# A change to a kernel

A Trainium2 kernel in raw Bass. Each change is traced through the code before it is run; then its result is given, and at the end why.

## The inputs

From the reference program:

~~~python
D_MODEL = 1024
BATCH = 1
SEQ = 256
DEPTH = 1
DIFF_HEADS = D_MODEL // 256
DIFF_QK_DIM = 64
DIFF_V_DIM = 2 * DIFF_QK_DIM
DIFF_WIDTH = DIFF_HEADS * DIFF_V_DIM
MOBA_HEADS = D_MODEL // 128
MOBA_HEAD_DIM = 64
MOBA_WIDTH = MOBA_HEADS * MOBA_HEAD_DIM
MOBA_BLOCK = 256
MOBA_TOPK = 3
MIX_WIDTH = DIFF_WIDTH + MOBA_WIDTH
Q_BLOCK = 128
DIFF_QK_COLS = DIFF_HEADS * 2 * DIFF_QK_DIM
IN_COLS = 2 * DIFF_QK_COLS + DIFF_WIDTH + 3 * MOBA_WIDTH
REL_BUCKETS = 32
REL_MAX_DIST = 128
N_BIAS_COLS = 2 * DIFF_HEADS + MOBA_HEADS
PEER_HEADS = 8
PEER_NKEYS = 128
PEER_N_EXPERTS = PEER_NKEYS * PEER_NKEYS
PEER_KEY_DIM = 128
PEER_TOPK = 16
PEER_CHUNK = 128
NORM_EPS = 1e-6
NEG_INF = -1e30
kernel_name = 'hymba_diffattn_moba_peer_block'
_drawn_inputs = setup_inputs
def setup_inputs(seed: int = 0) -> dict:
    key = jax.random.key(seed)
    ks = jax.random.split(key, 18)
    D = D_MODEL
    f32 = jnp.float32
    nrm = lambda k, shape, s: jax.random.normal(k, shape, f32) * s
    return {
        'x': nrm(ks[0], (BATCH, SEQ, D), 1.0),
        'c': nrm(ks[1], (BATCH, D), 1.0),
        'rel_bias': nrm(ks[2], (REL_BUCKETS, N_BIAS_COLS), 0.5),
        'w_ada': nrm(ks[3], (DEPTH, D, 6 * D), D ** -0.5),
        'b_ada': nrm(ks[4], (DEPTH, 6 * D), 0.02),
        'norm1_g': 1.0 + nrm(ks[5], (DEPTH, D), 0.05),
        'w_in': nrm(ks[6], (DEPTH, D, IN_COLS), D ** -0.5),
        'diff_lambda': nrm(ks[7], (DEPTH, 4, DIFF_QK_DIM), 0.1),
        'diff_subln_g': 1.0 + nrm(ks[8], (DEPTH, DIFF_V_DIM), 0.05),
        'w_out': nrm(ks[9], (DEPTH, MIX_WIDTH, D), MIX_WIDTH ** -0.5),
        'norm2_g': 1.0 + nrm(ks[10], (DEPTH, D), 0.05),
        'peer_wq': nrm(ks[11], (DEPTH, D, PEER_HEADS * 2 * PEER_KEY_DIM), D ** -0.5),
        'peer_keys': nrm(ks[12], (DEPTH, PEER_HEADS, 2, PEER_NKEYS, PEER_KEY_DIM), PEER_KEY_DIM ** -0.5),
        'peer_u': nrm(ks[13], (DEPTH, PEER_N_EXPERTS, D), D ** -0.5),
        'peer_v': nrm(ks[14], (DEPTH, PEER_N_EXPERTS, D), PEER_HEADS ** -0.5),
        'final_g': 1.0 + nrm(ks[15], (D,), 0.05),
    }
def setup_inputs(seed=0):
    import zlib
    import numpy as np
    out = dict(_drawn_inputs(seed))
    spreads = {}
    factors = {}
    for name, (base, spread) in spreads.items():
        noise = np.random.default_rng([zlib.crc32(name.encode()), seed]).standard_normal(out[name].shape)
        drawn = base * np.exp(spread * noise) if base else spread * noise
        out[name] = __import__('jax').numpy.asarray(drawn.astype(out[name].dtype))
    for name, factor in factors.items():
        out[name] = (out[name] * factor).astype(out[name].dtype)
    return out
~~~

## The kernel

This version passes the check below. Parts that the changes do not touch are left out, as marked.

~~~python
from contextlib import ExitStack
import concourse.bass as bass
from concourse import mybir
P = 128
D = 1024
SEQ = 256
DC = D // P
TT = SEQ // P
DIFF_HEADS = 4
MOBA_HEADS = 8
DH = 64
GW = 256
MAPS = 2 * DIFF_HEADS + MOBA_HEADS
PAIRS = MAPS // 2
UNITS = TT * PAIRS
REL_BUCKETS = 32
HEADS = 8
TOPK = 16
HK = HEADS * TOPK
KEYS = 128
LISTS = 2 * HEADS
BLOCKS = 128
STREAM = 2 * BLOCKS
RAW = 5
# ... lines 25 to 31 stand in the diff
GATE_AT = 52
GT = 4
# ... lines 34 to 38 left out
EPS = 1e-6
MASKED = -1e30
LAMBDA_INIT = 0.8 - 0.6
QK_SCALE = DH ** -0.5
TABLE = P - 1 + SEQ
LOG_BUCKETS = [16, 19, 21, 24, 27, 31, 35, 40, 46, 52, 59, 67, 77, 87, 99, 113]
PIECE = DC * D
ALU = mybir.AluOpType
ACT = mybir.ActivationFunctionType
AX = mybir.AxisListType
# ... lines 49 to 56 left out
def hybrid_peer_layer(nc, x, c_col, c_row, rel_t, w_mod, w_gate, cols, b_row, lam, final_g,
                      w_in, w_out, wq, keys_t, u_t, v_b, out):
    base = (nc.sbuf_base + 31) // 32 * 32
    with ExitStack() as ctx:
        ctx.enter_context(nc.sbuf_tensor("arena", [P, 52900], F32))
        def at(name, word, shape, dt=F32):
            return nc.alloc_sbuf_tensor_at(name, shape, dt, offset=base + 4 * word)
        def sem(name):
            return ctx.enter_context(nc.semaphore(name))
        R = [0, PIECE, 2 * PIECE, 3 * PIECE, 4 * PIECE]
        RAW0, X0, M0, G20, S0 = 40960, 45056, 47104, 51200, 52224
        act = at("act", 0, [P, BLOCKS, SEQ])
# ... lines 69 to 83 stand in the diff
        probT = at("probT", R[1] + 6144, [P, 2, 4, P])
        g1b = at("g1b", R[1] + 7168, [P, D])
        qk = at("qk", R[3], [P, 2 * PAIRS, SEQ])
        nat = at("nat", R[3] + 4096, [P, TT, D])
        acc = at("acc", R[3] + 6144, [P, D])
        crow = at("crow", R[3] + 7168, [P, D])
# ... lines 90 to 99 left out
        part = at("part", R[2] + 1280, [P, 2, HEADS, TOPK])
# ... lines 101 to 107 left out
        h2r = at("h2r", R[4] + 4096, [P, 2, DC, SEQ], F32R)
# ... lines 109 to 111 left out
        acc_g2 = at("acc_g2", RAW0, [P, D])
# ... lines 113 to 117 left out
        diag = at("diag", RAW0 + 1536, [P, TT, P])
        hT = at("hT", RAW0 + 2048, [P, DC, SEQ])
        xs = at("xs", X0, [P, TT, D])
        bias = at("bias", M0, [P, MAPS, SEQ])
        diff_out = at("diff_out", M0, [P, TT, 512])
        head_junk = at("head_junk", M0 + 1024, [P, TT * DIFF_HEADS, P])
        keys = at("keys", M0 + 2048, [P, LISTS, KEYS])
# ... lines 125 to 134 left out
        ident = at("ident", S0, [P, P])
# ... lines 136 to 148 left out
        bcol = small_cols[:, 0:4 * DC].rearrange("p (n c) -> p n c", n=4)
# ... lines 150 to 152 left out
        a2 = sm("a2", [P, 2, DC])
        sq = sm("sq", [P, 3, TT])
        rstd = sm("rstd", [P, 3, TT])
        sq_cols = sm("sq_cols", [P, TT, D // GW])
# ... lines 157 to 168 left out
        banks = ctx.enter_context(nc.psum_tensor("banks", [P, 8, 512], F32))
        bank = [banks[:, n, :] for n in range(8)]
        scratch = nc.dram_tensor("bias_table", [MAPS, TABLE], F32, kind="Internal")
        c_in, small_in, lam_sem, rel_in, g1row_in, g2row_in, fin_in = map(
            sem, ("c_in", "small_in", "lam_sem", "rel_in", "g1row_in", "g2row_in", "fin_in"))
        x_in = [sem(f"x_in{t}") for t in range(TT)]
        shift_in = [sem(f"shift_in{c}") for c in range(DC)]
# ... lines 176 to 182 stand in the diff
        bias_in = [sem(f"bias_in{n}") for n in range(2)]
        const_ready, ones_ready, pool_step = map(sem, ("const_ready", "ones_ready", "pool_step"))
# ... lines 185 to 191 stand in the diff
        rstd_ready, xn_ready = map(sem, ("rstd_ready", "xn_ready"))
        xT_ready, hT_ready, h_high, h_split, proj_out = map(
            sem, ("xT_ready", "hT_ready", "h_high", "h_split", "proj_out"))
        group_high, group_low, out_low, query_low, group_done = map(
            sem, ("group_high", "group_low", "out_low", "query_low", "group_done"))
        scores_ready, logits_ready, max_ready, exp_done, attn_ready = map(
            sem, ("scores_ready", "logits_ready", "max_ready", "exp_done", "attn_ready"))
        pT_ready, pT_out, pv_done, pv_out, head_sq, nat_ready = map(
            sem, ("pT_ready", "pT_out", "pv_done", "pv_out", "head_sq", "nat_ready"))
        mixT_ready, mix_high, mix_split, x1_ready = map(sem, ("mixT_ready", "mix_high", "mix_split", "x1_ready"))
        x2T_ready, h2T_even, h2T_odd, h2_high, h2_split = map(
            sem, ("x2T_ready", "h2T_even", "h2T_odd", "h2_high", "h2_split"))
# ... lines 204 to 210 left out
        wh_ready, wl_ready, peer_ready, x2_ready, final_ready = map(
            sem, ("wh_ready", "wl_ready", "peer_ready", "x2_ready", "final_ready"))
        block = ctx.enter_context(nc.Block())
        GROUPS = [(n, col) for n in ("win0", "win1a", "win1b", "win2", "wo", "wq0", "wq1")
                  for col in range(0, wide_of[n], GW)]
# ... lines 216 to 247 stand in the diff
            return GT * min(max(n - GATE_AT, 0), NG)
# ... lines 249 to 255 left out
        def _(sp):
            def load(name, dst, src):
                sp.dma_start(dst[:, :, :], src).then_inc(loaded[name], 16)
# ... lines 259 to 284 left out
            sp.wait_ge(sc1_ready, DC)
            load("win1b", full["win1b"], w_in[1][:, :, D // 2:D])
            sp.wait_ge(table_out, 16)
# ... lines 288 to 310 stand in the diff
            sp.wait_ge(h2_split, DC // 2)
            for n in range(STREAM):
                if n >= RAW:
                    sp.wait_ge(block_used, n - RAW + 1)
                sp.dma_start(raw[n % RAW][:, :], u_t[n] if n < BLOCKS else v_b[n - BLOCKS]
                             ).then_inc(raw_full[n % RAW], 16)
            sp.wait_ge(wl_ready, BLOCKS)
# ... lines 318 to 324 left out
        def _(pool):
# ... lines 326 to 334 left out
            half = REL_BUCKETS // 2
            nc.gpsimd.tensor_copy(table[:, P - 1:P - 1 + half], rel[:, 0:half]).then_inc(table_built, 1)
            for n, lo in enumerate(LOG_BUCKETS):
                hi = (LOG_BUCKETS + [SEQ])[n + 1]
                nc.gpsimd.tensor_copy(table[:, P - 1 + lo:P - 1 + hi],
                                      rel[:, half + n:half + n + 1].broadcast_to([MAPS, hi - lo])
# ... lines 341 to 358 stand in the diff
                                            high_slot(w)[:, :, e * P:(e + 1) * P].bitcast(F32), ALU.subtract
                                            ).then_inc(group_low, 1)
# ... lines 361 to 365 left out
        def _(sc):
# ... lines 367 to 377 left out
            nc.scalar.activation(rstd[:, 0, :], sq[:, 0, :], ACT.Sqrt).then_inc(rooted, 1)
            sc.wait_ge(rstd_ready, 1)
            sc.wait_ge(squared, 1)
            nc.scalar.activation(nat[:, 0, :], xs[:, 0, :], ACT.Copy, scale=rstd[:, 0, 0:1]).then_inc(xn_ready, 1)
# ... lines 382 to 391 stand in the diff
                c = 2 * b
                sc.wait_ge(mod_ready, nth)
                n, col = place(c)
# ... lines 395 to 399 left out
                nc.scalar.activation(dst[:, 0, c:c + 2, :], hT[:, c:c + 2, :], ACT.Copy).then_inc(done, 1)
# ... lines 401 to 407 stand in the diff
                        sc.wait_ge(table_out, 16)
                    nc.scalar.activation(v[:, :, n:n + GW], src.rearrange("p (t n) -> p t n", t=TT), ACT.Copy
                                         ).then_inc(proj_out, 1)
                else:
                    n += PAIRS if kind == "k" else 0
                    nc.scalar.activation(qk[:, n:n + 2, :].rearrange("p a s -> p (a s)"), src, ACT.Copy,
                                         scale=QK_SCALE if kind == "q" else 1.0).then_inc(proj_out, 1)
            def exps(a):
                nk = (unit(a)[1] + 1) * P
                sc.wait_ge(max_ready, a + 1)
                if a >= 2:
                    sc.wait_ge(pT_ready, a - 1)
                for m in range(2):
                    nc.scalar.activation(prob[:, a % 2, m, 0:nk], logit[:, a % 2, m, 0:nk], ACT.Exp,
                                         bias=nmax[:, a, m:m + 1], accum_out=psum_[:, a, m:m + 1]
                                         ).then_inc(exp_done, 1)
            def pT_copy(a):
# ... lines 425 to 429 left out
                nc.scalar.activation(probT[:, a % 2, 0:n, :].rearrange("p n q -> p (n q)"),
                                     bank[pT_bank(a)][:, 0:n * P], ACT.Copy).then_inc(pT_out, 1)
            for c in range(DC):
                n, col = x_place(c)
                sc.wait_ge(mod_ready, c + 1)
# ... lines 435 to 464 stand in the diff
                    nc.scalar.activation(diff_out[:, :, :], banks[:, 6:8, :], ACT.Copy).then_inc(pv_out, 1)
                if a == UNITS - 2:
                    sc.wait_ge(var_ready, 2)
                    nc.scalar.activation(hrs[:, :], hsq[:, :], ACT.Sqrt).then_inc(rooted, 1)
# ... lines 469 to 559 left out
        def _(pe):
            def to_columns(src, done, chunks, place, scaled=False):
                for c in chunks:
                    for t in range(TT):
                        b, col = place(c)
                        dst, here = bank[b][:, col + t * P:col + (t + 1) * P], src[:, t, c * P:(c + 1) * P]
                        if scaled:
                            last = nc.tensor.matmul(dst, here, diag[:, t, :], start=True, stop=True)
                        else:
                            last = nc.tensor.transpose(dst, here, ident[:, :])
# ... lines 570 to 616 stand in the diff
                        if g == 0 and e == 0 and c % 2 == 0:
# ... lines 618 to 622 left out
                for e in range(2):
                    out, here = bank[4 + g][:, e * GW:(e + 1) * GW], slice(e * P, (e + 1) * P)
                    for c in range(DC):
# ... lines 626 to 654 stand in the diff
            for c in range(DC):
                if c in (2, 4):
# ... lines 657 to 670 stand in the diff
                                            qk[rows, PAIRS + j, 0:nk], start=True, stop=True)
                last.then_inc(scores_ready, 1)
            def transposes(a):
                moba, t, _ = unit(a)
                if moba:
# ... lines 676 to 687 stand in the diff
                        last = nc.tensor.transpose(bank[pT_bank(a)][:, n * P:(n + 1) * P],
                                                   prob[:, a % 2, m, kb * P:(kb + 1) * P], ident[:, :])
                last.then_inc(pT_ready, 1)
# ... lines 691 to 699 stand in the diff
                for m in range(1 + moba):
                    w, c0 = (DH, (2 * j + m) * DH) if moba else (P, j * P)
                    v0 = 512 * moba + c0
                    for kb in range(t + 1):
# ... lines 704 to 727 stand in the diff
            weigh(UNITS - 1)
# ... lines 729 to 736 left out
            to_columns(nat, x2T_ready, range(DC), place_h2)
# ... lines 738 to 746 stand in the diff
            pe.wait_ge(loaded["keys"], 16)
# ... lines 748 to 817 left out
            for n in range(BLOCKS):
                if n == TURN_AT:
                    pe.wait_ge(chosen_ready, 1)
                    for t in range(TT):
                        for k in range(3):
                            last = nc.tensor.transpose(bank[6 + t][:, k * P:(k + 1) * P], chosen[:, t, k, :],
                                                       ident[:, :])
                        last.then_inc(cT_ready, 1)
                if 0 <= n - GATE_AT < NG:
                    gates(n - GATE_AT)
                u_block(n)
            pe.wait_ge(rows_read, 3)
            pe.wait_ge(s_out, TT * LISTS // 4)
            for j in range(BLOCKS):
                v_block(j)
        @block.vector
        def _(ve):
            steps = [0]
            ada_steps = [0]
            def link(ins):
                steps[0] += 1
                ins.then_inc(v_step, 1)
                ve.wait_ge(v_step, steps[0])
            def add_chunk(dst, w, c, done=None):
                if c == 0:
                    ins = nc.vector.tensor_scalar(dst[:, :], w[:, 0, :], cact[:, 0:1], None, ALU.mult)
                else:
                    ve.wait_ge(ada_step, ada_steps[0])
                    ins = nc.vector.scalar_tensor_tensor(out=dst[:, :], in0=w[:, c, :], scalar=cact[:, c:c + 1],
                                                         in1=dst[:, :], op0=ALU.mult, op1=ALU.add)
                if c < DC - 1:
                    ins.then_inc(ada_step, 1)
                    ada_steps[0] += 1
                else:
                    ins.then_inc(done, 1)
            def mod_chunk(w, a, kind, col, c):
# ... lines 854 to 880 stand in the diff
            def odd_chunk(a, b, nth, place, src_ready, odd):
                c = 2 * b + 1
                ve.wait_ge(mod_ready, nth)
                n, col = place(c)
# ... lines 885 to 887 left out
            def rest(dst, b, high, done):
                two = slice(2 * b, 2 * b + 2)
                ve.wait_ge(high, b + 1)
                nc.vector.tensor_tensor(dst[:, 1, two, :], hT[:, two, :], dst[:, 0, two, :].bitcast(F32),
                                        ALU.subtract).then_inc(done, 1)
# ... lines 893 to 916 left out
            for n in range(2):
                nc.vector.tensor_tensor_reduce(out=lam_t[:, n, :], in0=lam_in[:, 2 * n * DH:(2 * n + 1) * DH],
                                               in1=lam_in[:, (2 * n + 1) * DH:(2 * n + 2) * DH], scale=1.0,
                                               scalar=0.0, op0=ALU.mult, op1=ALU.add,
# ... lines 921 to 929 stand in the diff
            nc.vector.tensor_scalar(sub08[:, :], sub, 1.0 - LAMBDA_INIT, None, ALU.mult)
            def logits(a):
                moba, t, j = unit(a)
                nk = (t + 1) * P
                m0 = 2 * (j + DIFF_HEADS * moba)
                b0 = score_banks(a)[0]
                ve.wait_ge(scores_ready, a + 1)
                if a >= 2:
                    ve.wait_ge(exp_done, 2 * (a - 1))
                if a == 8:
                    ve.wait_ge(bias_in[1], 16)
                nc.vector.tensor_tensor(logit[:, a % 2, :, 0:nk], banks[:, b0:b0 + 2, 0:nk],
                                        bias[:, m0:m0 + 2, 0:nk][:, :, ::-1], ALU.add).then_inc(logits_ready, 1)
                ve.wait_ge(logits_ready, a + 1)
                nc.vector.tensor_reduce(nmax[:, a, :], logit[:, a % 2, :, 0:nk], AX.X, ALU.max,
                                        negate=True).then_inc(max_ready, 1)
            def combine(a):
                _, t, j = unit(a)
                nk = (t + 1) * P
                ve.wait_ge(exp_done, 2 * (a + 1))
                link(nc.vector.reciprocal(rsum[:, a, :], psum_[:, a, :]))
                link(nc.vector.tensor_scalar(rlam[:, a:a + 1], rsum[:, a, 1:2], neglam[:, 0:1], None, ALU.mult))
                link(nc.vector.tensor_scalar(prob[:, a % 2, 1, 0:nk], prob[:, a % 2, 1, 0:nk], rlam[:, a:a + 1],
                                             None, ALU.mult))
# ... lines 954 to 991 stand in the diff
                        nc.vector.tensor_tensor(nat[:, t, 0:512].rearrange("p (h d) -> p h d", d=P),
# ... lines 993 to 1015 left out
                                            ALU.subtract).then_inc(mix_split, 1)
# ... lines 1017 to 1023 stand in the diff
                cols = slice(g * GW, (g + 1) * GW)
                ve.wait_ge(group_done, WO + g + 1)
                link(nc.vector.tensor_tensor(nat[:, :, cols], bank[4 + g].rearrange("p (t n) -> p t n", t=TT),
                                             spread(g1b[:, cols], 1, TT), ALU.mult))
                nc.vector.tensor_tensor(xs[:, :, cols], xs[:, :, cols], nat[:, :, cols], ALU.add
# ... lines 1029 to 1045 stand in the diff
            nc.vector.tensor_scalar(sq[:, 1, :], sq[:, 1, :], 1.0 / D, EPS, ALU.mult, ALU.add).then_inc(var_ready, 1)
            ve.wait_ge(rooted, 3)
            nc.vector.reciprocal(rstd[:, 1, :], rstd[:, 1, :]).then_inc(rstd_ready, 1)
            ve.wait_ge(rstd_ready, 2)
            nc.vector.tensor_scalar(nat[:, 0, :], xs[:, 0, :], rstd[:, 1, 0:1], None, ALU.mult).then_inc(xn_ready, 1)
            for b in range(DC // 2):
                odd_chunk(a2, b, DC + 1, place_h2, x2T_ready, h2T_odd)
                if b:
                    rest(h2r, b - 1, h2_high, h2_split)
# ... lines 1055 to 1061 stand in the diff
            nc.vector.tensor_scalar(g2b[:, :], g2b[:, :], 1.0 / GATE_SCALE, None, ALU.mult).then_inc(rows_read, 1)
            def top16(vals, idx, src, n):
                for k in range(0, TOPK, 8):
# ... lines 1065 to 1204 left out
    rows = {
        "x": np.asarray(x)[0],
        "c_col": column(np.asarray(c)[0]),
        "rel_t": np.ascontiguousarray(np.asarray(rel_bias)[:, maps].T),
        "c_row": np.ascontiguousarray(np.asarray(c).reshape(1, D)),
        "w_mod": np.ascontiguousarray(np.asarray(w_ada)[0].reshape(D, 6, DC, P).transpose(1, 3, 2, 0)[[0, 1, 3, 4]]),
# ... lines 1211 to 1230 left out
~~~

## The check

Each version is built for the chip and then run in the instruction-level simulator with its race detector on. The run must end, and the outputs must be finite and agree with the reference within bounds. A version can fail by a data race, a semaphore race, a deadlock, NaN or inf, wrong values, a read of memory that it has not written, or a refusal by the build. The simulator fills memory that was never written with NaN and refuses most reads of bytes that still belong to an earlier tile.

## Change 1, to the kernel above

~~~diff
--- before.py
+++ after.py
@@ -25,7 +25,7 @@
 HI = 3
 WS = 3
 WHOLE = 6
-LATE = 13
+LATE = 11
 EXP_AT = 38
 POOL_LOW = 46
 TURN_AT = 46
@@ -69,15 +69,15 @@
         sc1_w = at("sc1_w", R[0], [P, DC, D])
         sh1_w = at("sh1_w", R[2], [P, DC, D])
         g1_w = at("g1_w", R[4], [P, DC, D])
-        sc2_w = at("sc2_w", R[0], [P, DC, D])
-        sh2_w = at("sh2_w", R[2], [P, DC, D])
+        early = at("early", R[1], [P, DC // 2, D])
+        sc2_w = [at("sc2_w", R[0] + 4096, [P, DC // 2, D]), early]
+        sh2_w = [at("sh2_w", R[0], [P, DC // 2, D]), early]
         g2_w = at("g2_w", R[1], [P, DC, D])
         place = {"win0": R[4], "win1a": R[1] + 4096, "win1b": R[0], "win2": R[2], "wo": R[4], "wq0": R[0], "wq1": R[2]}
         wide_of = {n: D // 2 if n in ("win1a", "win1b") else D for n in place}
         full = {n: at(n, w, [P, DC, wide_of[n]]) for n, w in place.items()}
-        low_of = {n: at(n + "_low", w, [P, DC, wide_of[n]], F32R) for n, w in place.items()}
-        high_of = [at("high0", R[3] + 4096, [P, DC, GW], F32R), at("high1", RAW0 + 2048, [P, DC, GW], F32R),
-                   at("high2", R[3], [P, DC, GW], F32R), at("high3", R[3] + 2048, [P, DC, GW], F32R)]
+        low_of = {n: at(n + "_low", place[n], [P, DC, D], F32R) for n in ("wo", "wq0", "wq1")}
+        high_of = [at("high0", R[3], [P, DC, GW], F32R), at("high1", R[3] + 2048, [P, DC, GW], F32R)]
         hh = at("hh", R[1], [P, 2, DC, SEQ], F32R)
         logit = at("logit", R[1] + 4096, [P, 2, 2, SEQ])
         prob = at("prob", R[1] + 5120, [P, 2, 2, SEQ])
@@ -176,7 +176,7 @@
         scale_in = [sem(f"scale_in{c}") for c in range(DC)]
         win0_in = [sem(f"win0_in{c}") for c in range(DC)]
         win1a_in = [sem(f"win1a_in{c}") for c in range(DC)]
-        names = ("win1b", "win2", "g1", "sc2", "sh2", "wo", "wq0", "g2", "wq1", "keys")
+        names = ("win1b", "win2", "g1", "sc2a", "sc2b", "sh2a", "sh2b", "wo", "wq0", "g2", "wq1", "keys")
         loaded = {n: sem(f"loaded_{n}") for n in names}
         raw_full = [sem(f"raw_full{n}") for n in range(RAW)]
         table_built, table_out, out_done = map(sem, ("table_built", "table_out", "out_done"))
@@ -185,7 +185,7 @@
         cact_ready, squared, rooted, diag_ready, lam_exp, lam_ready = map(
             sem, ("cact_ready", "squared", "rooted", "diag_ready", "lam_exp", "lam_ready"))
         v_step = sem("v_step")
-        ada_step = sem("ada_step")
+        ada_step, sc2_read, sh2_read = map(sem, ("ada_step", "sc2_read", "sh2_read"))
         crow_in, crow_ready, sc1_ready, sh1_ready, mod_ready = map(
             sem, ("crow_in", "crow_ready", "sc1_ready", "sh1_ready", "mod_ready"))
         var_ready, acc_ready, rows_ready, rows_read = map(sem, ("var_ready", "acc_ready", "rows_ready", "rows_read"))
@@ -216,32 +216,26 @@
         N_IN, N_OUT = 12, 4
         WO, WQ = N_IN, N_IN + N_OUT
         GIVES = [(kind, n * (GW if kind == "v" else 2)) for n in range(4) for kind in "qkv"]
-        STEPS = [(g, e, third) for g in range(WHOLE, N_IN) for e in range(2) for third in range(3)]
-        FIRST = 3
-        FILL = [3, 2, 3, 2, 3, 2, 3, 3, 2, 3, 2, 3, 2]
+        STEPS = [(g, e, quarter) for g in range(WHOLE, N_IN) for e in range(2) for quarter in range(4)]
+        FIRST = 4
+        FILL = [4] * LATE
         assert FIRST + sum(FILL) == len(STEPS) and len(FILL) == LATE
         def steps_at(a):
             return STEPS[FIRST + sum(FILL[:a]):FIRST + sum(FILL[:a + 1])]
         def done_at(a):
-            return [g for g, e, third in steps_at(a) if (e, third) == (1, 2)]
-        def early(g, a):
-            return (g, 1, 2) in steps_at(a)[:3]
+            return [g for g, e, quarter in steps_at(a) if (e, quarter) == (1, 3)]
         def high_slot(w):
-            return high_of[w % 2 if w < N_IN else 2 + w % 2]
-        ADA = ["g1", "sc2", "sh2", "g2"]
-        ada_w = {"g1": g1_w, "sc2": sc2_w, "sh2": sh2_w, "g2": g2_w}
+            return high_of[w % 2]
         def unit(a):
             return a // 8, a // 2 % TT, a // 4 % 2 * 2 + a % 2
         def score_banks(a):
-            return (3, 4) if a > LATE and (a - LATE) % 2 else (0, 1)
+            return (4, 5) if a % 2 else (0, 1)
         def pT_bank(a):
-            return 5 if a > LATE and (a - LATE) % 2 else 2
+            return 3 if a == UNITS - 2 else 2
         def whole_bank(g):
             return (0, 1, 2, 5, 6, 7)[g]
         def x_place(c):
             return 3 + c // 2 % 2, c % 2 * SEQ
-        def same_banks(a):
-            return a if a <= LATE else a - 1
         def s_bank(g):
             return (4, 5, 2, 3)[g % 4]
         def gated_before(n):
@@ -288,23 +282,25 @@
             load_bias(0)
             sp.wait_ge(sh1_ready, DC)
             load("win2", full["win2"], w_in[2])
+            load("sc2a", sc2_w[0], w_mod[3][:, 0:DC // 2, :])
+            load("sc2b", sc2_w[1], w_mod[3][:, DC // 2:DC, :])
             load_bias(1)
             sp.wait_ge(group_done, WHOLE)
+            load("g1", g1_w, w_gate[0])
             sp.dma_start(g1b[:, :], b_row[0:1, :].broadcast_to([P, D])).then_inc(g1row_in, 16)
             sp.dma_start(g2b[:, :], b_row[1:2, :].broadcast_to([P, D])).then_inc(g2row_in, 16)
-            load("g1", g1_w, w_gate[0])
             sp.wait_ge(group_done, 8)
-            load("sc2", sc2_w, w_mod[3])
+            load("sh2a", sh2_w[0], w_mod[2][:, 0:DC // 2, :])
+            sp.wait_ge(sc2_read, DC)
+            load("sh2b", sh2_w[1], w_mod[2][:, DC // 2:DC, :])
             sp.wait_ge(acc_ready, 1)
             load("wo", full["wo"], w_out)
             sp.wait_ge(group_done, N_IN)
-            load("sh2", sh2_w, w_mod[2])
-            sp.wait_ge(acc_ready, 2)
+            load("wq1", full["wq1"], wq[1])
+            sp.wait_ge(sh2_read, DC)
             load("wq0", full["wq0"], wq[0])
             sp.wait_ge(logits_ready, UNITS)
             load("keys", keys, keys_t)
-            sp.wait_ge(acc_ready, 3)
-            load("wq1", full["wq1"], wq[1])
             sp.wait_ge(x1_ready, N_OUT)
             load("g2", g2_w, w_gate[1])
             sp.wait_ge(rows_ready, 3)
@@ -341,18 +337,13 @@
                                       ).then_inc(table_built, 1)
             pool.wait_ge(table_built, 2 + len(LOG_BUCKETS))
             pool.dma_start(scratch.ap(), table[:, :]).then_inc(table_out, 16)
-            for w, (name, col) in list(enumerate(GROUPS))[WHOLE:]:
-                if w == WO:
-                    pool.wait_ge(pv_out, 1)
-                    nc.gpsimd.tensor_tensor(head_junk[:, :, :].rearrange("p h d -> p (h d)"),
-                                            diff_out[:, :, :].rearrange("p t d -> p (t d)"),
-                                            diff_out[:, :, :].rearrange("p t d -> p (t d)"), ALU.mult
-                                            ).then_inc(head_sq, 1)
-                if WO <= w <= WQ:
-                    continue
-                if w == WQ + 1:
-                    pool.wait_ge(query_low, 2)
-                pool.wait_ge(group_high, w - WHOLE + 1)
+            pool.wait_ge(pv_out, 1)
+            nc.gpsimd.tensor_tensor(head_junk[:, :, :].rearrange("p h d -> p (h d)"),
+                                    diff_out[:, :, :].rearrange("p t d -> p (t d)"),
+                                    diff_out[:, :, :].rearrange("p t d -> p (t d)"), ALU.mult).then_inc(head_sq, 1)
+            pool.wait_ge(query_low, 2)
+            for w, (name, col) in list(enumerate(GROUPS))[WQ + 1:]:
+                pool.wait_ge(group_high, w - WO + 1)
                 for e in range(2):
                     c = slice(col + e * P, col + (e + 1) * P)
                     nc.gpsimd.tensor_tensor(low_of[name][:, :, c], full[name][:, :, c],
@@ -382,10 +373,7 @@
             def high_group(w):
                 name, col = GROUPS[w]
                 sc.wait_ge(loaded[name], 16)
-                if w == WHOLE + 1:
-                    sc.wait_ge(h_split, DC // 2)
-                if w > WHOLE:
-                    sc.wait_ge(group_done, w - 1)
+                sc.wait_ge(group_done, w - 1 if w >= WO + 2 else N_IN)
                 nc.scalar.activation(high_slot(w)[:, :, :], full[name][:, :, col:col + GW], ACT.Copy
                                      ).then_inc(group_high, 1)
             def high_columns(dst, a, b, nth, place, src_ready, even, odd, done):
@@ -401,7 +389,7 @@
             def proj_copy(g):
                 sc.wait_ge(group_done, g + 1)
                 kind, n = GIVES[g]
-                src = bank[whole_bank(g) if g < WHOLE else 4 - g % 2]
+                src = bank[whole_bank(g) if g < WHOLE else 3]
                 if kind == "v":
                     if g == 2:
                         sc.wait_ge(lam_ready, 2)
@@ -435,30 +423,16 @@
                 sc.wait_ge(xT_ready, c // 2 * 2 + 2)
                 nc.scalar.activation(hT[:, c, :], bank[n][:, col:col + SEQ], ACT.Identity, scale=a1[:, 0, c:c + 1],
                                      bias=a1[:, 1, c:c + 1]).then_inc(hT_ready, 1)
-            for b in range(DC // 2):
-                sc.wait_ge(hT_ready, 2 * b + 2)
-                nc.scalar.activation(hh[:, 0, 2 * b:2 * b + 2, :], hT[:, 2 * b:2 * b + 2, :], ACT.Copy
-                                     ).then_inc(h_high, 1)
             sc.wait_ge(lam_ready, 2)
             nc.scalar.activation(lexp[:, :], lsum[:, :], ACT.Exp).then_inc(lam_exp, 1)
-            high_group(WHOLE)
             for g in range(WHOLE):
                 proj_copy(g)
-            high_group(WHOLE + 1)
+            exps(0)
             for a in range(UNITS):
-                if a < LATE:
-                    exps(a)
-                    for g in (done_at(a - 1) if a else []):
-                        if g + 2 < N_IN and not early(g, a - 1):
-                            high_group(g + 2)
-                    for g in done_at(a):
-                        proj_copy(g)
-                        if g + 2 < N_IN and early(g, a):
-                            high_group(g + 2)
-                elif a == LATE:
-                    exps(a)
-                if a >= LATE and a + 1 < UNITS:
+                if a + 1 < UNITS:
                     exps(a + 1)
+                for g in done_at(a) if a < LATE else []:
+                    proj_copy(g)
                 pT_copy(a)
                 if a == 8:
                     sc.wait_ge(pv_done, 8)
@@ -570,47 +544,31 @@
                     last.then_inc(done, 1)
             def mod_row(src, half, dst):
                 return nc.tensor.matmul(dst, ones[:, :], src[:, half * 512:half * 512 + 512], start=True, stop=True)
-            def group_step(w, x, dst, rows, e, third, x_split=None):
+            def query_group(w, dst, first):
                 name, col = GROUPS[w]
                 high, low = high_slot(w), low_of[name]
-                out = dst[:, e * 256:(e + 1) * 256]
-                here = slice(e * P, (e + 1) * P)
-                if third < 2:
-                    if e == 0 and third == 0:
-                        pe.wait_ge(group_high, w - WHOLE + 1)
-                    for c in range(third * DC // 2, (third + 1) * DC // 2):
-                        if x_split is not None and e == 0 and c % 2 == 0:
-                            pe.wait_ge(x_split, c // 2 + 1)
+                pe.wait_ge(group_high, w - WO + 1)
+                for e in range(2):
+                    out = dst[:, e * 256:(e + 1) * 256]
+                    for c in range(DC):
+                        if first and e == 0 and c % 2 == 0:
+                            pe.wait_ge(h2_split, c // 2 + 1)
                         for part in range(2):
-                            if rows:
-                                nc.tensor.matmul(out, x[:, part, c, here], high[:, c, :],
-                                                 start=(c == 0 and part == 0), stop=False)
-                            else:
-                                nc.tensor.matmul(out, high[:, c, here], x[:, part, c, :],
-                                                 start=(c == 0 and part == 0), stop=False)
-                    return
-                if w == WQ:
-                    pe.wait_ge(query_low, e + 1)
-                else:
-                    pe.wait_ge(group_low, 2 * (w - WHOLE - (5 if w > WQ else 0)) + (2 if rows else 1 + e))
-                for c in range(DC):
-                    if rows:
-                        last = nc.tensor.matmul(out, x[:, 0, c, here], low[:, c, col:col + GW],
+                            nc.tensor.matmul(out, high[:, c, e * P:(e + 1) * P], h2r[:, part, c, :],
+                                             start=(c == 0 and part == 0), stop=False)
+                    if w == WQ:
+                        pe.wait_ge(query_low, e + 1)
+                    else:
+                        pe.wait_ge(group_low, 2 * (w - WQ - 1) + 1 + e)
+                    for c in range(DC):
+                        last = nc.tensor.matmul(out, low[:, c, col + e * P:col + (e + 1) * P], h2r[:, 0, c, :],
                                                 start=False, stop=(c == DC - 1))
-                    else:
-                        last = nc.tensor.matmul(out, low[:, c, col + e * P:col + (e + 1) * P], x[:, 0, c, :],
-                                                start=False, stop=(c == DC - 1))
-                if e == 1:
-                    last.then_inc(group_done, 1)
-            def group(w, x, dst, rows, x_split=None):
-                for e in range(2):
-                    for third in range(3):
-                        group_step(w, x, dst, rows, e, third, x_split)
+                last.then_inc(group_done, 1)
             def out_group(g):
                 w = WO + g
                 name, col = GROUPS[w]
                 high, low = high_slot(w), low_of[name]
-                pe.wait_ge(group_high, w + 1 - WHOLE)
+                pe.wait_ge(group_high, g + 1)
                 for e in range(2):
                     out, here = bank[4 + g][:, e * GW:(e + 1) * GW], slice(e * P, (e + 1) * P)
                     for c in range(DC):
@@ -626,29 +584,34 @@
                         last = nc.tensor.matmul(out, hh[:, 0, c, here], low[:, c, col:col + GW],
                                                 start=False, stop=(c == DC - 1), skip_group_check=True)
                 last.then_inc(group_done, 1)
-            def proj_step(g, e, third):
-                if g >= WHOLE + 2 and (e, third) == (0, 0):
-                    pe.wait_ge(proj_out, g - 1)
-                group_step(g, hh, bank[4 - g % 2], GIVES[g][0] == "v", e, third, h_split if g == WHOLE else None)
+            def plain(g, e, chunks, dst, first, final):
+                name, col = GROUPS[g]
+                out = dst[:, e * 256:(e + 1) * 256]
+                for c in chunks:
+                    if GIVES[g][0] == "v":
+                        last = nc.tensor.matmul(out, hT[:, c, e * P:(e + 1) * P], full[name][:, c, col:col + GW],
+                                                start=(first and c == 0 and e == 0), stop=(c == DC - 1),
+                                                skip_group_check=True)
+                    else:
+                        last = nc.tensor.matmul(out, full[name][:, c, col + e * P:col + (e + 1) * P], hT[:, c, :],
+                                                start=(first and c == 0 and e == 0), stop=(c == DC - 1),
+                                                skip_group_check=True)
+                if final:
+                    last.then_inc(group_done, 1)
+            def proj_step(g, e, quarter):
+                if (e, quarter) == (0, 0):
+                    pe.wait_ge(loaded[GROUPS[g][0]], 16)
+                    if g > WHOLE:
+                        pe.wait_ge(proj_out, g)
+                plain(g, e, range(2 * quarter, 2 * quarter + 2), bank[3], True, (e, quarter) == (1, 3))
             def whole_chunk(c):
                 pe.wait_ge(hT_ready, c + 1)
                 pe.wait_ge(win0_in[c], 16)
                 for g in range(WHOLE):
-                    name, col = GROUPS[g]
-                    if name == "win1a" and col == 0:
+                    if g == 4:
                         pe.wait_ge(win1a_in[c], 16)
                     for e in range(2):
-                        out = bank[whole_bank(g)][:, e * 256:(e + 1) * 256]
-                        if GIVES[g][0] == "v":
-                            last = nc.tensor.matmul(out, hT[:, c, e * P:(e + 1) * P], full[name][:, c, col:col + GW],
-                                                    start=(c == 0 and e == 0), stop=(c == DC - 1),
-                                                    skip_group_check=True)
-                        else:
-                            last = nc.tensor.matmul(out, full[name][:, c, col + e * P:col + (e + 1) * P], hT[:, c, :],
-                                                    start=(c == 0 and e == 0), stop=(c == DC - 1),
-                                                    skip_group_check=True)
-                    if c == DC - 1:
-                        last.then_inc(group_done, 1)
+                        plain(g, e, [c], bank[whole_bank(g)], True, e == 1 and c == DC - 1)
             pe.wait_ge(const_ready, 2)
             pe.wait_ge(xn_ready, TT)
             to_columns(nat, xT_ready, range(4), x_place)
@@ -657,14 +620,15 @@
                     pe.wait_ge(hT_ready, c)
                     to_columns(nat, xT_ready, range(c + 2, c + 4), x_place)
                 whole_chunk(c)
-            for step in STEPS[:FIRST]:
-                proj_step(*step)
             def scores(a):
                 moba, t, j = unit(a)
                 j += DIFF_HEADS * moba
                 nk = (t + 1) * P
-                if a > 0:
-                    pe.wait_ge(logits_ready, same_banks(a))
+                if a >= 2:
+                    pe.wait_ge(logits_ready, a - 1)
+                pe.wait_ge(proj_out, 3 * (a // 4) + 2)
+                if a == 1:
+                    pe.wait_ge(proj_out, 4)
                 for m in range(2):
                     rows = slice(m * DH, (m + 1) * DH)
                     last = nc.tensor.matmul(bank[score_banks(a)[m]][:, 0:nk], qk[rows, j, t * P:(t + 1) * P],
@@ -676,12 +640,12 @@
                     pe.wait_ge(exp_done, 2 * (a + 1))
                 else:
                     pe.wait_ge(attn_ready, a + 1)
-                if a > 0:
-                    pe.wait_ge(pT_out, same_banks(a))
+                if a == UNITS - 2:
+                    pe.wait_ge(rows_read, 2)
+                elif a > 0:
+                    pe.wait_ge(pT_out, a if a < UNITS - 2 else a - 1)
                 if a == 0:
-                    pe.wait_ge(proj_out, 3)
-                if a == LATE + 1:
-                    pe.wait_ge(rows_read, 2)
+                    pe.wait_ge(proj_out, WHOLE)
                 for m in range(1 + moba):
                     for kb in range(t + 1):
                         n = m * (t + 1) + kb
@@ -691,9 +655,7 @@
             def weigh(a):
                 moba, t, j = unit(a)
                 pe.wait_ge(pT_out, a + 1)
-                if a == 0:
-                    pe.wait_ge(proj_out, WHOLE)
-                if a >= 8 and a % 4 == 0:
+                if a % 4 == 0:
                     pe.wait_ge(proj_out, 3 * (a // 4 + 1))
                 if a == 8:
                     pe.wait_ge(pv_out, 1)
@@ -704,24 +666,24 @@
                         last = nc.tensor.matmul(bank[6 + t][:, c0:c0 + w], probT[:, a % 2, m * (t + 1) + kb, :],
                                                 v[:, kb, v0:v0 + w], start=(kb == 0), stop=(kb == t))
                 last.then_inc(pv_done, 1)
-            pe.wait_ge(proj_out, 2)
             scores(0)
+            for step in STEPS[:FIRST // 2]:
+                proj_step(*step)
+            scores(1)
+            for step in STEPS[FIRST // 2:FIRST]:
+                proj_step(*step)
             for a in range(UNITS):
                 for step in steps_at(a) if a < LATE else []:
                     proj_step(*step)
-                if a in (10, 11):
-                    pe.wait_ge(acc_ready, 1)
-                    if a == 11:
+                if a in (LATE + 1, LATE + 2):
+                    if a == LATE + 1:
+                        pe.wait_ge(proj_out, N_IN)
+                        pe.wait_ge(acc_ready, 1)
+                    else:
                         pe.wait_ge(rows_read, 1)
-                    mod_row(acc[:, :], a - 10, bank[5]).then_inc(rows_ready, 1)
+                    mod_row(acc, a - LATE - 1, bank[3]).then_inc(rows_ready, 1)
                 transposes(a)
-                if a < LATE:
-                    if a % 4 == 3:
-                        pe.wait_ge(proj_out, 3 * (a // 4 + 1) + 2)
-                    scores(a + 1)
-                if a == LATE - 1:
-                    pe.wait_ge(proj_out, N_IN)
-                if LATE - 1 <= a < UNITS - 2:
+                if a + 2 < UNITS:
                     scores(a + 2)
                 if a >= 1:
                     weigh(a - 1)
@@ -738,9 +700,9 @@
             for g in range(LISTS // 2):
                 if g >= 4:
                     pe.wait_ge(q_out, g - 3)
-                group(WQ + g, h2r, bank[4 + g % 4], False, h2_split if g == 0 else None)
+                query_group(WQ + g, bank[4 + g % 4], g == 0)
                 if g == 5:
-                    pe.wait_ge(acc_ready, 4)
+                    pe.wait_ge(acc_ready, 2)
                     for half in range(2):
                         last = mod_row(acc_g2, half, bank[half])
                     last.then_inc(rows_ready, 1)
@@ -854,27 +816,19 @@
                 return nc.vector.tensor_tensor_reduce(out=w[:, c, :], in0=w[:, c, :], in1=crow[:, :], scale=1.0,
                                                       scalar=bcol[:, col, c:c + 1], op0=ALU.mult, op1=ALU.add,
                                                       accum_out=a[:, kind, c:c + 1])
-            def ada(k, chunks):
+            def gate_sum(dst, name, w, chunks):
                 for c in chunks:
                     if c == 0:
-                        ve.wait_ge(loaded[ADA[k]], 16)
-                    if k in (0, 3):
-                        add_chunk(acc if k == 0 else acc_g2, ada_w[ADA[k]], c, acc_ready)
-                    else:
-                        ins = mod_chunk(ada_w[ADA[k]], a2, k - 1, k + 1, c)
-                        if c == DC - 1:
-                            ins.then_inc(acc_ready, 1)
-            def root(n, nth, count):
-                ve.wait_ge(squared, count)
-                if n == 1:
-                    link(nc.vector.tensor_reduce(sq[:, 1, :], sq_cols[:, :, :], AX.X, ALU.add))
-                nc.vector.tensor_scalar(sq[:, n, :], sq[:, n, :], 1.0 / D, EPS, ALU.mult, ALU.add
-                                        ).then_inc(var_ready, 1)
-                ve.wait_ge(rooted, nth)
-                link(nc.vector.reciprocal(rstd[:, n, :], rstd[:, n, :]))
-                for t in range(TT):
-                    nc.vector.tensor_scalar(diag[:, t, :], ident[:, :], rstd[:, n, t:t + 1], None, ALU.mult
-                                            ).then_inc(diag_ready, 1)
+                        ve.wait_ge(loaded[name], 16)
+                    add_chunk(dst, w, c, acc_ready)
+            def mod2(name, w, kind, chunks, done):
+                for c in chunks:
+                    if c % (DC // 2) == 0:
+                        ve.wait_ge(loaded[name + "ab"[c // (DC // 2)]], 16)
+                    nc.vector.tensor_tensor_reduce(out=w[c // (DC // 2)][:, c % (DC // 2), :],
+                                                   in0=w[c // (DC // 2)][:, c % (DC // 2), :], in1=crow[:, :], scale=1.0,
+                                                   scalar=bcol[:, kind + 2, c:c + 1], op0=ALU.mult, op1=ALU.add,
+                                                   accum_out=a2[:, kind, c:c + 1]).then_inc(done, 1)
             def modulate(a, n, c):
                 nc.vector.scalar_tensor_tensor(out=a[:, 0, c], in0=a[:, 0, c], scalar=1.0, in1=gain[:, n, c],
                                                op0=ALU.add, op1=ALU.mult).then_inc(mod_ready, 1)
@@ -921,9 +875,6 @@
                                                accum_out=lsum[:, n:n + 1]).then_inc(lam_ready, 1)
             for c in range(2, DC):
                 mod_columns(c)
-            ve.wait_ge(cact_ready, 1)
-            for b in range(DC // 2):
-                rest(hh, b, h_high, h_split)
             ve.wait_ge(lam_exp, 1)
             link(nc.vector.scalar_tensor_tensor(out=neglam[:, :], in0=lexp[:, 1:2], scalar=-LAMBDA_INIT,
                                                 in1=lexp[:, 0:1], op0=ALU.add, op1=ALU.subtract))
@@ -954,38 +905,35 @@
                 nc.vector.scalar_tensor_tensor(out=prob[:, a % 2, 0, 0:nk], in0=prob[:, a % 2, 0, 0:nk],
                                                scalar=rsum[:, a, 0:1], in1=prob[:, a % 2, 1, 0:nk],
                                                op0=ALU.mult, op1=ALU.add).then_inc(attn_ready, 1)
-            def row_add(n, src, dst):
-                ve.wait_ge(rows_ready, n)
-                ve.wait_ge(g1row_in, 16)
-                nc.vector.tensor_tensor(dst, src, dst, ALU.add).then_inc(rows_read, 1)
+            def sums(a, n):
+                if 3 <= a < 7:
+                    mod2("sc2", sc2_w, 0, range(2 * a - 6 + n, 2 * a - 5 + n), sc2_read)
+                if 7 <= a < 11:
+                    gate_sum(acc, "g1", g1_w, range(2 * a - 14 + n, 2 * a - 13 + n))
+                if 11 <= a < 15:
+                    mod2("sh2", sh2_w, 1, range(2 * a - 22 + n, 2 * a - 21 + n), sh2_read)
             ve.wait_ge(bias_in[0], 16)
-            SUMS = {4: (0, 0), 5: (0, 2), 6: (0, 4), 7: (0, 6), 8: (1, 0), 9: (1, 2), 10: (1, 4), 11: (1, 6)}
-            def sums(a, n):
-                if a in SUMS:
-                    k, c = SUMS[a]
-                    ada(k, range(c + n, c + n + 1))
-            for a in range(8):
-                logits(a)
-                sums(a, 0)
-                combine(a)
-                sums(a, 1)
-            logits(8)
-            for a in range(8, UNITS):
-                if a in (10, 11):
-                    row_add(a - 9, bank[5], g1b[:, (a - 10) * 512:(a - 9) * 512])
-                if a < LATE:
-                    sums(a, 0)
-                    sums(a, 1)
+            ve.wait_ge(cact_ready, 1)
+            logits(0)
+            for a in range(UNITS):
                 if a + 1 < UNITS:
                     logits(a + 1)
+                sums(a, 0)
+                if a < 8:
+                    combine(a)
+                sums(a, 1)
                 if a == LATE:
                     ve.wait_ge(head_sq, 1)
                     link(nc.vector.tensor_reduce(hsq[:, :], head_junk[:, :, :], AX.X, ALU.add))
                     nc.vector.tensor_scalar(hsq[:, :], hsq[:, :], 1.0 / P, EPS, ALU.mult, ALU.add
                                             ).then_inc(var_ready, 1)
+                if a in (LATE + 1, LATE + 2):
+                    half = a - LATE - 1
+                    cols = slice(half * 512, (half + 1) * 512)
+                    ve.wait_ge(rows_ready, half + 1)
+                    ve.wait_ge(g1row_in, 16)
+                    nc.vector.tensor_tensor(g1b[:, cols], bank[3], g1b[:, cols], ALU.add).then_inc(rows_read, 1)
                 if a == UNITS - 1:
-                    sums(a, 0)
-                    sums(a, 1)
                     ve.wait_ge(rooted, 2)
                     link(nc.vector.reciprocal(hrs[:, :], hrs[:, :]))
                     for t in range(TT):
@@ -1017,7 +965,7 @@
             def low_part(w, e, done):
                 name, col = GROUPS[w]
                 cols = slice(col + e[0] * P, col + e[1] * P)
-                ve.wait_ge(group_high, w + 1 - WHOLE)
+                ve.wait_ge(group_high, w - WO + 1)
                 nc.vector.tensor_tensor(low_of[name][:, :, cols], full[name][:, :, cols],
                                         high_slot(w)[:, :, e[0] * P:e[1] * P].bitcast(F32), ALU.subtract).then_inc(done, 1)
             def residual(g):
@@ -1029,17 +977,14 @@
                                         ).then_inc(x1_ready, 1)
             low_part(WO, (0, 2), out_low)
             low_part(WO + 1, (0, 2), out_low)
-            ada(2, range(0, 3))
+            ve.wait_ge(sc2_read, DC)
+            ve.wait_ge(sh2_read, DC)
+            modulate(a2, 1, slice(0, DC))
             residual(0)
             low_part(WO + 2, (0, 2), out_low)
-            ada(2, range(3, 4))
             residual(1)
             low_part(WO + 3, (0, 2), out_low)
-            ada(2, range(4, 6))
             residual(2)
-            ada(2, range(6, DC))
-            ve.wait_ge(acc_ready, 3)
-            modulate(a2, 1, slice(0, DC))
             residual(3)
             ve.wait_ge(squared, 1 + TT * N_OUT)
             link(nc.vector.tensor_reduce(sq[:, 1, :], sq_cols[:, :, :], AX.X, ALU.add))
@@ -1055,7 +1000,7 @@
             rest(h2r, DC // 2 - 1, h2_high, h2_split)
             for e in range(2):
                 low_part(WQ, (e, e + 1), query_low)
-            ada(3, range(DC))
+            gate_sum(acc_g2, "g2", g2_w, range(DC))
             ve.wait_ge(g2row_in, 16)
             ve.wait_ge(rows_ready, 3)
             link(nc.vector.tensor_tensor(g2b[:, :], banks[:, 0:2, :].rearrange("p b n -> p (b n)"), g2b[:, :], ALU.add))
~~~

### Trace

1. Hunks in order.
- LATE goes from 13 to 11.
- sc2 and sh2 weights are split into half buffers, with `early` at R[1]. `low_of` covers only wo, wq0 and wq1. `high_of` shrinks to the two R[3] slots.
- Load names are split; `sc2_read` and `sh2_read` are added.
- Projection steps become quarters, `score_banks` is (0,1)/(4,5), and `pT_bank` is 2, or 3 at a=14.
- The SP load order changes. Pool drops the low parts below WQ+1.
- Scalar drops `hh` conversion and runs `exps` one unit ahead.
- PE projects from plain `hT` into bank 3 and scores two units ahead.
- Vector replaces `ada` by `gate_sum` and `mod2`, moves `logits(a+1)` first, and modulates `a2` earlier.

2. Word ranges. R is 0, 8192, 16384, 24576, 32768. sc2_w[0] is 4096..8191, `early` is 8192..12287, sh2_w[0] is 0..4095. win1b is 0..4095, win1a is 12288..16383, win2 is 16384..24575. g1_w, win0 and wo share 32768..40959. hT is 43008..45055. Everything stays inside the 52900-word arena.

3. Do the early loads overwrite live data? sc2a lies on the upper half of sc1_w, and SP has passed `sp.wait_ge(sc1_ready, DC)`. sc2b lies on the old `hh`, which no projection uses now; win1a starts just after it. sh2a lands on win1b after `sp.wait_ge(group_done, 8)`, and groups 6 and 7 are its only readers. sh2b reuses `early` after `sc2_read` reaches 8. Buffers declared in left-out lines near R[1] cannot be checked.

4. Later loads. g1 replaces win0 after group_done 6, and win0 feeds groups 0..3. wo replaces g1 after acc_ready 1. wq1 replaces win2 after group_done 12. wq0 covers 0..8191 after sh2_read 8, when both sh2a and the older sc2a have been read. g2 still waits for x1_ready.

5. Are the reduction chunks complete? sc2 at a=3 gives c=0,1 and at a=6 gives 6,7. g1 runs at a=7..10 and sh2 at a=11..14, eight chunks each. `mod2` waits for half a at c=0 and half b at c=4. Its `bcol` index kind+2 gives 2 and 3, equal to the old k+1 for k=1,2. `acc_ready` now ends at 2, and PE waits for 2 before the g2 row. `modulate(a2...)` sits behind both read counts at 8.

6. Step counts: six groups × 2 × 4 = 48, and 4 + 11·4 = 48. Group 6 finishes at a=0, 7 at 2, 8 at 4, 9 at 6, 10 at 8, 11 at 10. Scalar copies each at the same a.

7. Bank 3 accumulation. `start` holds only for c=0, e=0. The Trainium skill on PSUM says this clears the bits of the whole bank on the quadrants written, so e=1, c=0 overwrites its disjoint columns and later chunks add. The next group waits `pe.wait_ge(proj_out, g)`: group 7 needs 7, meaning group 6 has been copied. The initial xT contents of bank 3 were read by hT_ready 8, which `whole_chunk(7)` waited for.

8. Score banks. scores(0) uses banks 0,1 after proj_out 2. scores(1) uses 4,5: bank 5 held whole group 3, closed by `pe.wait_ge(proj_out, 4)`, and bank 4 held xT, closed by hT_ready 8. scores(2) waits logits_ready 1 and scores(15) waits 14, so each bank pair has been read. The q/k thresholds are 2, 5, 8, 11. At PE a=10, scores(12) needs 11, and group 10 is copied at scalar a=8.

9. Is there a cycle at the start? PE issues scores(0), two steps, scores(1), two steps, group 6's last four, then transposes(0). Vector runs logits(0), logits(1), combine(0). Scalar runs exps(0), exps(1), proj_copy(6), pT_copy(0). Transposes(0) needs attn_ready 1, which depends only on exps(0). win1b needs only SP's earlier waits. PE at a=1 needs proj_out 7, which scalar supplies after group 6 ends. No cycle.

10. Is there one in the middle? At PE a=3, proj_out 8 needs exps(3), hence logits(3) at vector a=2, hence scores(3) from PE a=1; its pT_ready 2 comes from transposes(1). At a=8 scalar waits pv_done 8, given by weigh(7) at PE a=8; weigh(8) comes later and waits pv_out. Pool's head square then serves vector a=11.

11. Prob and logit slots: exps(2) waits pT_ready 1 before slot 0 is overwritten, and logits(2) waits exp_done 2. combine(1) uses slot 1, while exps(3) waits pT_ready 2. The added lookahead is covered. Logit lies on win1a, but scores(0) follows every whole matmul on PE, whose matmuls complete in program order by the Trainium skill's TensorE page.

12. Bank 3 at the tail. a=12 waits proj_out 12 and acc_ready 1, then writes the first row. a=13 waits rows_read 1. transposes(14) waits rows_read 2. transposes(15) uses bank 2 after pT_out 14, which covers unit 13. Vector a=13 needs scores(14), issued at PE a=12, and sh2b, already released by sc2_read. The order makes progress. weigh(14) waits for the copy from bank 3.

13. High and low slots. high_of[0] and [1] overlie qk, so early wo conversion would matter. `exps(15)` precedes the loop's end on scalar and depends on scores(15). `high_group` also waits group_done 12. For w=14 it waits 13, freeing slot 0. Counts restart at WO: out_group needs g+1, WQ needs 5, Pool's first is 6. group_low for w=17 starts at 1. The exact `high_group` calls are in left-out lines.

14. Does `hh` at mix time collide with sh2_w[1]? The last mod2 is at vector a=14, before vector produces `nat` for the mix. The Trainium skill calls VectorE's queue strict FIFO, and a=15 has linked waits after it. The scalar write follows mixT; its wait is left out. The old first users of `hh` are gone, together with their h_high and h_split waits.

15. Legality. Plain `hT` and `full` are both F32 in SBUF with 256 output columns. Pool touches SBUF only. `root`, `ada` and `same_banks` have no printed caller left. Dropping the split arithmetic removes no product term, since full fp32 weights are multiplied directly.

16. Weighing. No printed line leaves a fault. The riskiest new access is sh2b into `early`, closed by `sp.wait_ge(sc2_read, DC)`, with its later reuse as `hh` resting on vector order. The remaining doubt is unseen aliases and waits. The forecast is that the version will pass.

Verdict before the run: it passes the check (chance of passing: 82 in 100).

### Result

The version passed the check. It also gave the right result on a Trainium2 chip.

## Why change 1 passed

A near version failed with a data race:

~~~text
PsumBankConflict: PSUM bank conflict (core 0): PE WRITE(banks) and the earlier PE WRITE(banks) both use PSUM bank 0, partitions 0-31, and nothing orders them: the earlier instruction is PE instruction #113 and engine PE is only synchronized with PE instructions through #104. PSUM collision: two Tensor Engine matmuls from different row tiles (stationary operands at SBUF partitions 0 and 64, tiling mode 64x128) write the same PSUM bank quadrant (partitions 0-127 and 0-127) without ordering. The PE array runs different row tiles of one tiling mode concurrently; on trn2 this is NRT error 1004 (PSUM_COLLISION) at 4 or more fp32 columns per matmul and silently wrong sums at 1-2 columns.
[cut]
~~~

From that version to this one (the hunks that bear on the fault; 10 others are left out):

~~~diff
--- before.py
+++ after.py
@@ -229,8 +229,8 @@
         def unit(a):
             return a // 8, a // 2 % TT, a // 4 % 2 * 2 + a % 2
-        def score_bank(a):
-            return a % 2
+        def score_banks(a):
+            return (4, 5) if a % 2 else (0, 1)
         def pT_bank(a):
-            return (2, 5)[a % 2]
+            return 3 if a == UNITS - 2 else 2
         def whole_bank(g):
             return (0, 1, 2, 5, 6, 7)[g]
@@ -628,7 +628,9 @@
                     pe.wait_ge(logits_ready, a - 1)
                 pe.wait_ge(proj_out, 3 * (a // 4) + 2)
+                if a == 1:
+                    pe.wait_ge(proj_out, 4)
                 for m in range(2):
                     rows = slice(m * DH, (m + 1) * DH)
-                    last = nc.tensor.matmul(bank[score_bank(a)][:, m * nk:(m + 1) * nk], qk[rows, j, t * P:(t + 1) * P],
+                    last = nc.tensor.matmul(bank[score_banks(a)[m]][:, 0:nk], qk[rows, j, t * P:(t + 1) * P],
                                             qk[rows, PAIRS + j, 0:nk], start=True, stop=True)
                 last.then_inc(scores_ready, 1)
@@ -877,4 +884,5 @@
                 nk = (t + 1) * P
                 m0 = 2 * (j + DIFF_HEADS * moba)
+                b0 = score_banks(a)[0]
                 ve.wait_ge(scores_ready, a + 1)
                 if a >= 2:
@@ -882,5 +890,5 @@
                 if a == 8:
                     ve.wait_ge(bias_in[1], 16)
-                nc.vector.tensor_tensor(logit[:, a % 2, :, 0:nk], bank[score_bank(a)][:, 0:2 * nk].rearrange("p (m k) -> p m k", m=2),
+                nc.vector.tensor_tensor(logit[:, a % 2, :, 0:nk], banks[:, b0:b0 + 2, 0:nk],
                                         bias[:, m0:m0 + 2, 0:nk][:, :, ::-1], ALU.add).then_inc(logits_ready, 1)
                 ve.wait_ge(logits_ready, a + 1)
~~~

The easiest place to break was the pair of matmuls inside `scores`. `rows = slice(m * DH, (m + 1) * DH)` starts the stationary operand at SBUF partition 0 for m=0 and 64 for m=1, so the pair occupies different row tiles of one tiling mode. The PSUM skill page and the message give the same rule: the PE array may run such tiles concurrently, and they may not write one bank quadrant unordered.

No wait stands between the two matmuls. What keeps them apart is `bank[score_banks(a)[m]]`: banks 0 and 1 for even a, 4 and 5 for odd a. Vector reads the pair through `banks[:, b0:b0 + 2, 0:nk]`. Reuse two units later waits `logits_ready` for a-1.

The near version wrote both maps through `bank[score_bank(a)][:, m * nk:(m + 1) * nk]`. Disjoint columns did not help. Its message reports bank 0, operands at partitions 0 and 64, tiling mode 64x128, PE #113 synchronized only through #104. The message does not name the source lines, but among the printed matmuls only those of `scores` take a stationary operand that starts at partition 64, so the pair is the m=0 and m=1 matmuls of an even unit. The kernel before the change also used two banks per unit, (3, 4) or (0, 1). No chip run of the near version is shown; the passing version gave the right result on a chip.

The trace in hindsight. One clause is false, without harm: step 9 says that `attn_ready` 1 depends only on exps(0), but combine(0) also stands behind logits(1) in Vector's queue, which waits for scores(1); PE issues scores(1) before transposes(0), so there is still no cycle. Step 8 did most to decide the forecast: it placed the scores in 0,1 and 4,5, and matched bank reuse to `proj_out` and `logits_ready`. It asked only whether earlier contents had been read, and never whether the unordered m=0 and m=1 matmuls may share a bank, so the row-tile rule that broke the near version was missed. The riskiest access named, sh2b into `early`, was not where the near version failed. Steps 3, 13 and 14 left aliases, the `high_group` calls and the mix-time `hh` wait to omitted lines; the pass shows no fault in them under this check. Steps 6, 7 and 12 recount correctly.

To carry over. When a change reassigns PSUM banks for matmuls of one tiling mode whose stationary operands start at partitions 0 and 64, check that no unordered pair writes the same bank quadrant; disjoint columns are not enough, and checking reuse against readers does not cover this.
